# Meta-token attention rearranged over PSUM banks, with its small tiles resized, and the multi-scale pooling weights, in the two-block hybrid kernel

A Trainium2 kernel in Tile, reviewed for correctness before it was run.

## The reference

~~~python
import jax
import jax.numpy as jnp
from jax import lax
import numpy as np
import math
import jax, jax.numpy as jnp
D_MODEL = 1024
BATCH = 1
SEQ = 256
DEPTH = 2
CHUNK = 64
N_META = 16
N_HEADS_A = 8
HEAD_DIM = 64
D_A = N_HEADS_A * HEAD_DIM
N_IDX_HEADS = 8
IDX_DIM = HEAD_DIM
TOPK_MAX = 256
POOL_WINDOWS = (2, 4, 8, 16)
N_POOL_GROUPS = len(POOL_WINDOWS)
D_B = D_MODEL // 2
POOL_GROUP_DIM = D_B // N_POOL_GROUPS
Q_BLOCK = 128
ROPE_THETA = 10000.0
EPS = 1e-6
NEG_INF = -1e30
IN_WIDTHS = (D_A, HEAD_DIM, HEAD_DIM, D_A, D_B, D_B, N_IDX_HEADS * IDX_DIM, IDX_DIM, N_IDX_HEADS, 2 * D_MODEL)
D_IN = sum(IN_WIDTHS)
def rms_norm(x, g):
    xf = x.astype(jnp.float32)
    y = xf * lax.rsqrt(jnp.mean(xf * xf, axis=-1, keepdims=True) + EPS)
    return (y * g.astype(jnp.float32)).astype(x.dtype)
def rope_tables(length, dim):
    inv_freq = 1.0 / (ROPE_THETA ** (jnp.arange(0, dim, 2, dtype=jnp.float32) / dim))
    ang = jnp.arange(length, dtype=jnp.float32)[:, None] * inv_freq[None, :]
    ang = jnp.concatenate([ang, ang], axis=-1)
    return jnp.cos(ang), jnp.sin(ang)
def apply_rope(x, cos, sin):
    half = x.shape[-1] // 2
    xf = x.astype(jnp.float32)
    rot = jnp.concatenate([-xf[..., half:], xf[..., :half]], axis=-1)
    return (xf * cos + rot * sin).astype(x.dtype)
def chunk_id(pos):
    return jnp.where(pos < N_META, 0, 1 + (pos - N_META) // CHUNK)
def indexer_sparse_attention(q, k, v, q_idx, k_idx, w_idx, k_top):
    B, T = q.shape[0], q.shape[1]
    n_blk = -(-T // Q_BLOCK)
    t_pad = n_blk * Q_BLOCK
    def to_blocks(a):
        a = jnp.pad(a, [(0, 0), (0, t_pad - T)] + [(0, 0)] * (a.ndim - 2))
        return jnp.moveaxis(a.reshape((B, n_blk, Q_BLOCK) + a.shape[2:]), 1, 0)
    key_chunk = chunk_id(jnp.arange(T))
    query_chunk = chunk_id(jnp.arange(t_pad)).reshape(n_blk, Q_BLOCK)
    k_idx_f = k_idx.astype(jnp.float32)
    idx_scale = (N_IDX_HEADS ** -0.5) * (IDX_DIM ** -0.5)
    attn_scale = HEAD_DIM ** -0.5
    gather = jax.vmap(lambda table, ids: table[ids])
    def one_block(args):
        qb, qib, wib, qcb = args
        s = jnp.einsum('bqhd,bkd->bqhk', qib.astype(jnp.float32), k_idx_f)
        score = jnp.einsum('bqhk,bqh->bqk', jax.nn.relu(s), wib.astype(jnp.float32) * idx_scale)
        visible = key_chunk[None, :] <= qcb[:, None]
        score = jnp.where(visible[None], score, NEG_INF)
        _, sel = lax.top_k(score, k_top)
        valid = key_chunk[sel] <= qcb[None, :, None]
        kg = gather(k, sel)
        vg = gather(v, sel)
        logits = jnp.einsum('bqhd,bqkd->bqhk', qb, kg).astype(jnp.float32) * attn_scale
        logits = jnp.where(valid[:, :, None, :], logits, NEG_INF)
        p = jax.nn.softmax(logits, axis=-1).astype(vg.dtype)
        return jnp.einsum('bqhk,bqkd->bqhd', p, vg)
    out = lax.map(one_block, (to_blocks(q), to_blocks(q_idx), to_blocks(w_idx), query_chunk))
    return jnp.moveaxis(out, 0, 1).reshape(B, t_pad, N_HEADS_A, HEAD_DIM)[:, :T]
def multiscale_pool(u, pool_w, pool_b, pool_s):
    B, T, C = u.shape
    G = POOL_GROUP_DIM
    uf = u.astype(jnp.float32)
    cs = jnp.concatenate([jnp.zeros((B, 1, C), jnp.float32), jnp.cumsum(uf, axis=1)], axis=1)
    t1 = jnp.arange(1, T + 1, dtype=jnp.float32)
    means = []
    for g, w in enumerate(POOL_WINDOWS):
        csg = cs[..., g * G:(g + 1) * G]
        lag = jnp.concatenate([jnp.zeros((B, w, G), jnp.float32), csg[:, :T + 1 - w]], axis=1)
        cnt = jnp.minimum(t1, float(w))
        means.append((csg[:, 1:] - lag[:, 1:]) / cnt[None, :, None])
    pooled = (jnp.concatenate(means, axis=-1) - uf).astype(u.dtype).reshape(B, T, N_POOL_GROUPS, G)
    mixed = jnp.einsum('btgc,gcd->btgd', pooled, pool_w) + pool_b.reshape(N_POOL_GROUPS, G)
    return mixed.reshape(B, T, C) * pool_s
def hybrid_layer(x, norm_g, w_in, qn_g, kn_g, pool_w, pool_b, pool_s, w_a, w_b, w_out, cos, sin, k_top):
    B, T, _ = x.shape
    h = rms_norm(x, norm_g)
    proj = jnp.einsum('btd,de->bte', h, w_in)
    q, k, v, gate_a, u_b, gate_b, q_idx, k_idx, w_idx, merge = jnp.split(
        proj, np.cumsum(IN_WIDTHS)[:-1].tolist(), axis=-1)
    cos_h, sin_h = cos[:, None, :], sin[:, None, :]
    q = apply_rope(rms_norm(q.reshape(B, T, N_HEADS_A, HEAD_DIM), qn_g), cos_h, sin_h)
    k = apply_rope(rms_norm(k, kn_g), cos, sin)
    q_idx = apply_rope(q_idx.reshape(B, T, N_IDX_HEADS, IDX_DIM), cos_h, sin_h)
    k_idx = apply_rope(k_idx, cos, sin)
    attn = indexer_sparse_attention(q, k, v, q_idx, k_idx, w_idx, k_top).reshape(B, T, D_A)
    y_a = jnp.einsum('bte,ed->btd', attn * jax.nn.silu(gate_a), w_a)
    pooled = multiscale_pool(u_b, pool_w, pool_b, pool_s)
    y_b = jnp.einsum('bte,ed->btd', pooled * jax.nn.silu(gate_b), w_b)
    g_a, g_b = jnp.split(jax.nn.sigmoid(merge), 2, axis=-1)
    return x + jnp.einsum('btd,de->bte', g_a * y_a + g_b * y_b, w_out)
def first_inputs(seed: int = 0) -> dict:
    key = jax.random.key(seed)
    ks = jax.random.split(key, 12)
    def nrm(k, shape, scale):
        return scale * jax.random.normal(k, shape, jnp.float32)
    return {
        'x': nrm(ks[0], (BATCH, SEQ, D_MODEL), 1.0),
        'meta_tokens': nrm(ks[1], (N_META, D_MODEL), 1.0),
        'norm_gain': 1.0 + nrm(ks[2], (DEPTH, D_MODEL), 0.05),
        'w_in': nrm(ks[3], (DEPTH, D_MODEL, D_IN), D_MODEL ** -0.5),
        'q_norm_gain': 1.0 + nrm(ks[4], (DEPTH, HEAD_DIM), 0.05),
        'k_norm_gain': 1.0 + nrm(ks[5], (DEPTH, HEAD_DIM), 0.05),
        'pool_w': nrm(ks[6], (DEPTH, N_POOL_GROUPS, POOL_GROUP_DIM, POOL_GROUP_DIM), POOL_GROUP_DIM ** -0.5),
        'pool_b': nrm(ks[7], (DEPTH, D_B), 0.02),
        'pool_scale': 1.0 + nrm(ks[8], (DEPTH, D_B), 0.1),
        'w_branch_a': nrm(ks[9], (DEPTH, D_A, D_MODEL), D_A ** -0.5),
        'w_branch_b': nrm(ks[10], (DEPTH, D_B, D_MODEL), D_B ** -0.5),
        'w_out': nrm(ks[11], (DEPTH, D_MODEL, D_MODEL), D_MODEL ** -0.5),
    }
def first_block(x, meta_tokens, norm_gain, w_in, q_norm_gain, k_norm_gain, pool_w, pool_b, pool_scale,
              w_branch_a, w_branch_b, w_out):
    B, S, _ = x.shape
    k_top = min(TOPK_MAX, S // 4)
    meta = jnp.broadcast_to(meta_tokens.astype(x.dtype)[None], (B, N_META, D_MODEL))
    h = jnp.concatenate([meta, x], axis=1)
    T = S + N_META
    cos, sin = rope_tables(T, HEAD_DIM)
    for l in range(DEPTH):
        h = hybrid_layer(h, norm_gain[l], w_in[l], q_norm_gain[l], k_norm_gain[l], pool_w[l], pool_b[l],
                         pool_scale[l], w_branch_a[l], w_branch_b[l], w_out[l], cos, sin, k_top)
    return h[:, N_META:]
DEPTH_2 = 1
MEM_LEN = 256
D_FF = 2816
FFN_RES_WEIGHT = 0.5
CONV_A_WIDTH = D_MODEL
CONV_A_K = 3
SSM_D_INNER = 2 * D_MODEL
SSM_HEAD_DIM = 64
SSM_HEADS = SSM_D_INNER // SSM_HEAD_DIM
SSM_GROUPS = 4
SSM_STATE = 128
SSM_CONV_K = 4
SSM_CHUNK = 128
SSM_CONV_CH = SSM_D_INNER + 2 * SSM_GROUPS * SSM_STATE
XATTN_HEADS = 4
XATTN_HEAD_DIM = D_MODEL // XATTN_HEADS
XATTN_SCALE = 1.0 / math.sqrt(XATTN_HEAD_DIM)
IN_SIZES = (CONV_A_WIDTH, CONV_A_WIDTH, CONV_A_WIDTH,
            SSM_D_INNER, SSM_CONV_CH, SSM_HEADS,
            D_MODEL, D_MODEL)
D_IN_PROJ = sum(IN_SIZES)
IN_SPLITS = tuple(int(v) for v in np.cumsum(IN_SIZES)[:-1])
def rmsnorm(x, g):
    xf = x.astype(jnp.float32)
    y = xf * lax.rsqrt(jnp.mean(xf * xf, axis=-1, keepdims=True) + EPS)
    return (y * g.astype(jnp.float32)).astype(x.dtype)
def swiglu(u, w_gate_up, w_down):
    gate, up = jnp.split(u @ w_gate_up, 2, axis=-1)
    return (jax.nn.silu(gate) * up) @ w_down
def causal_dwconv(x, w):
    k, c = w.shape
    return lax.conv_general_dilated(
        x, w[:, None, :].astype(x.dtype), window_strides=(1,),
        padding=[(k - 1, 0)], dimension_numbers=('NWC', 'WIO', 'NWC'),
        feature_group_count=c)
def short_conv_branch(b_gate, c_gate, v, conv_w, w_out):
    return (b_gate * causal_dwconv(c_gate * v, conv_w)) @ w_out
def ssd_chunked(xh, dt, a, bm, cm):
    b, s, h, p = xh.shape
    g, n = bm.shape[-2:]
    k = h // g
    l = SSM_CHUNK
    c = s // l
    x = (xh.astype(jnp.float32) * dt[..., None]).reshape(b, c, l, g, k, p)
    la = (dt * a).reshape(b, c, l, g, k).transpose(0, 1, 3, 4, 2)
    acs = jnp.cumsum(la, axis=-1)
    bc = bm.astype(jnp.float32).reshape(b, c, l, g, n)
    cc = cm.astype(jnp.float32).reshape(b, c, l, g, n)
    seg = acs[..., :, None] - acs[..., None, :]
    causal = jnp.tril(jnp.ones((l, l), dtype=bool))
    decay = jnp.exp(jnp.where(causal, seg, -jnp.inf))
    cb = jnp.einsum('bclgn,bcsgn->bcgls', cc, bc)
    y_diag = jnp.einsum('bcgls,bcgkls,bcsgkp->bclgkp', cb, decay, x)
    decay_to_end = jnp.exp(acs[..., -1:] - acs)
    states = jnp.einsum('bclgn,bcgkl,bclgkp->bcgkpn', bc, decay_to_end, x)
    chunk_decay = jnp.exp(acs[..., -1])
    def step(carry, inp):
        st, dec = inp
        return carry * dec[..., None, None] + st, carry
    init = jnp.zeros((b, g, k, p, n), jnp.float32)
    _, prev = lax.scan(step, init, (jnp.moveaxis(states, 1, 0), jnp.moveaxis(chunk_decay, 1, 0)))
    prev = jnp.moveaxis(prev, 0, 1)
    y_off = jnp.einsum('bclgn,bcgkpn,bcgkl->bclgkp', cc, prev, jnp.exp(acs))
    return (y_diag + y_off).reshape(b, s, h, p)
def mamba2_branch(z, xbc, dt_raw, conv_w, conv_b, dt_bias, a_log, d_skip, norm_g, w_out):
    xbc = jax.nn.silu(causal_dwconv(xbc, conv_w) + conv_b.astype(xbc.dtype))
    xs, bm, cm = jnp.split(xbc, (SSM_D_INNER, SSM_D_INNER + SSM_GROUPS * SSM_STATE), axis=-1)
    b, s, _ = xs.shape
    xh = xs.reshape(b, s, SSM_HEADS, SSM_HEAD_DIM)
    dt = jax.nn.softplus(dt_raw.astype(jnp.float32) + dt_bias.astype(jnp.float32))
    a = -jnp.exp(a_log.astype(jnp.float32))
    y = ssd_chunked(xh, dt, a,
                    bm.reshape(b, s, SSM_GROUPS, SSM_STATE),
                    cm.reshape(b, s, SSM_GROUPS, SSM_STATE))
    y = y + d_skip.astype(jnp.float32)[:, None] * xh.astype(jnp.float32)
    yg = (y.reshape(b, s, SSM_D_INNER) * jax.nn.silu(z.astype(jnp.float32)))
    yg = yg.reshape(b, s, SSM_GROUPS, SSM_D_INNER // SSM_GROUPS)
    yg = yg * lax.rsqrt(jnp.mean(yg * yg, axis=-1, keepdims=True) + EPS)
    y = (yg.reshape(b, s, SSM_D_INNER) * norm_g.astype(jnp.float32)).astype(z.dtype)
    return y @ w_out
def memory_cross_attention(u, mem_n, w_q, w_kv, w_o):
    b, s, _ = u.shape
    m = mem_n.shape[1]
    q = (u @ w_q).reshape(b, s, XATTN_HEADS, XATTN_HEAD_DIM)
    k, v = jnp.split(mem_n @ w_kv, 2, axis=-1)
    k = k.reshape(b, m, XATTN_HEADS, XATTN_HEAD_DIM)
    v = v.reshape(b, m, XATTN_HEADS, XATTN_HEAD_DIM)
    scores = jnp.einsum('bshd,bmhd->bhsm', q, k).astype(jnp.float32) * XATTN_SCALE
    probs = jax.nn.softmax(scores, axis=-1).astype(v.dtype)
    o = jnp.einsum('bhsm,bmhd->bshd', probs, v).reshape(b, s, D_MODEL)
    return o @ w_o
def second_inputs(seed: int = 0) -> dict:
    key = jax.random.key(seed)
    ks = iter(jax.random.split(key, 40))
    def w(shape, fan_in):
        return jax.random.normal(next(ks), shape, jnp.float32) * (fan_in ** -0.5)
    def gain(shape):
        return 1.0 + 0.02 * jax.random.normal(next(ks), shape, jnp.float32)
    L = DEPTH_2
    x = jax.random.normal(next(ks), (BATCH, SEQ, D_MODEL), jnp.float32)
    mem = jax.random.normal(next(ks), (BATCH, MEM_LEN, D_MODEL), jnp.float32)
    dt0 = jnp.exp(jax.random.uniform(next(ks), (L, SSM_HEADS), jnp.float32,
                                     math.log(1e-3), math.log(1e-1)))
    dt_bias = dt0 + jnp.log(-jnp.expm1(-dt0))
    a_log = jnp.log(jax.random.uniform(next(ks), (L, SSM_HEADS), jnp.float32, 1.0, 16.0))
    return {
        "x": x,
        "mem": mem,
        "ffn1_norm": gain((L, D_MODEL)),
        "ffn1_w_gate_up": w((L, D_MODEL, 2 * D_FF), D_MODEL),
        "ffn1_w_down": w((L, D_FF, D_MODEL), D_FF),
        "mix_norm": gain((L, D_MODEL)),
        "w_in": w((L, D_MODEL, D_IN_PROJ), D_MODEL),
        "conv_a_w": w((L, CONV_A_K, CONV_A_WIDTH), CONV_A_K),
        "w_out_a": w((L, CONV_A_WIDTH, D_MODEL), CONV_A_WIDTH),
        "ssm_conv_w": w((L, SSM_CONV_K, SSM_CONV_CH), SSM_CONV_K),
        "ssm_conv_b": 0.02 * jax.random.normal(next(ks), (L, SSM_CONV_CH), jnp.float32),
        "ssm_dt_bias": dt_bias,
        "ssm_a_log": a_log,
        "ssm_d": gain((L, SSM_HEADS)),
        "ssm_norm": gain((L, SSM_D_INNER)),
        "w_out_ssm": w((L, SSM_D_INNER, D_MODEL), SSM_D_INNER),
        "w_mix_out": w((L, D_MODEL, D_MODEL), D_MODEL),
        "xattn_norm": gain((L, D_MODEL)),
        "mem_norm": gain((L, D_MODEL)),
        "w_q": w((L, D_MODEL, D_MODEL), D_MODEL),
        "w_kv": w((L, D_MODEL, 2 * D_MODEL), D_MODEL),
        "w_o_x": w((L, D_MODEL, D_MODEL), D_MODEL),
        "ffn2_norm": gain((L, D_MODEL)),
        "ffn2_w_gate_up": w((L, D_MODEL, 2 * D_FF), D_MODEL),
        "ffn2_w_down": w((L, D_FF, D_MODEL), D_FF),
        "final_norm": gain((D_MODEL,)),
    }
def second_block(x, mem, ffn1_norm, ffn1_w_gate_up, ffn1_w_down, mix_norm, w_in, conv_a_w,
              w_out_a, ssm_conv_w, ssm_conv_b, ssm_dt_bias, ssm_a_log, ssm_d, ssm_norm,
              w_out_ssm, w_mix_out, xattn_norm, mem_norm, w_q, w_kv, w_o_x,
              ffn2_norm, ffn2_w_gate_up, ffn2_w_down, final_norm):
    h = x
    for i in range(DEPTH_2):
        h = h + FFN_RES_WEIGHT * swiglu(rmsnorm(h, ffn1_norm[i]), ffn1_w_gate_up[i], ffn1_w_down[i])
        u = rmsnorm(h, mix_norm[i])
        proj = u @ w_in[i]
        a_b, a_c, a_v, z, xbc, dt_raw, g_a, g_b = jnp.split(proj, IN_SPLITS, axis=-1)
        y_a = short_conv_branch(a_b, a_c, a_v, conv_a_w[i], w_out_a[i])
        y_b = mamba2_branch(z, xbc, dt_raw, ssm_conv_w[i], ssm_conv_b[i], ssm_dt_bias[i],
                            ssm_a_log[i], ssm_d[i], ssm_norm[i], w_out_ssm[i])
        merged = jax.nn.sigmoid(g_a) * y_a + jax.nn.sigmoid(g_b) * y_b
        h = h + merged @ w_mix_out[i]
        h = h + memory_cross_attention(rmsnorm(h, xattn_norm[i]), rmsnorm(mem, mem_norm[i]),
                                       w_q[i], w_kv[i], w_o_x[i])
        h = h + FFN_RES_WEIGHT * swiglu(rmsnorm(h, ffn2_norm[i]), ffn2_w_gate_up[i], ffn2_w_down[i])
    return rmsnorm(h, final_norm)
def setup_inputs(seed=0):
    out = dict(first_inputs(seed))
    for name, value in second_inputs(seed + 1).items():
        if name != "x":
            out[name + "_2"] = value
    return out
def reference(
    x, meta_tokens, norm_gain, w_in, q_norm_gain, k_norm_gain, pool_w, pool_b, pool_scale,
    w_branch_a, w_branch_b, w_out, mem_2, ffn1_norm_2, ffn1_w_gate_up_2, ffn1_w_down_2,
    mix_norm_2, w_in_2, conv_a_w_2, w_out_a_2, ssm_conv_w_2, ssm_conv_b_2, ssm_dt_bias_2,
    ssm_a_log_2, ssm_d_2, ssm_norm_2, w_out_ssm_2, w_mix_out_2, xattn_norm_2, mem_norm_2, w_q_2,
    w_kv_2, w_o_x_2, ffn2_norm_2, ffn2_w_gate_up_2, ffn2_w_down_2, final_norm_2,
):
    x = first_block(
        x, meta_tokens, norm_gain, w_in, q_norm_gain, k_norm_gain, pool_w, pool_b, pool_scale,
        w_branch_a, w_branch_b, w_out,
    )
    return second_block(
        x, mem_2, ffn1_norm_2, ffn1_w_gate_up_2, ffn1_w_down_2, mix_norm_2, w_in_2, conv_a_w_2,
        w_out_a_2, ssm_conv_w_2, ssm_conv_b_2, ssm_dt_bias_2, ssm_a_log_2, ssm_d_2, ssm_norm_2,
        w_out_ssm_2, w_mix_out_2, xattn_norm_2, mem_norm_2, w_q_2, w_kv_2, w_o_x_2, ffn2_norm_2,
        ffn2_w_gate_up_2, ffn2_w_down_2, final_norm_2,
    )
_drawn_inputs = setup_inputs
def setup_inputs(seed=0):
    import zlib
    import numpy as np
    out = dict(_drawn_inputs(seed))
    spreads = {}
    factors = {'q_norm_gain': 7.481,
     'k_norm_gain': 7.002,
     'pool_b': 4.183,
     'ffn1_norm_2': 5.935,
     'mix_norm_2': 2.935,
     'ssm_conv_b_2': 4.957,
     'ssm_d_2': 64.0,
     'ssm_norm_2': 26.652,
     'xattn_norm_2': 8.0,
     'mem_norm_2': 8.0,
     'ffn2_norm_2': 22.948,
     'final_norm_2': 7.928}
    for name, (base, spread) in spreads.items():
        noise = np.random.default_rng([zlib.crc32(name.encode()), seed]).standard_normal(out[name].shape)
        drawn = base * np.exp(spread * noise) if base else spread * noise
        out[name] = jnp.asarray(drawn.astype(out[name].dtype))
    for name, factor in factors.items():
        out[name] = (out[name] * factor).astype(out[name].dtype)
    return out
~~~

## The kernel before

This version failed with a data race:

~~~text
PsumBankConflict: PSUM bank conflict (core 0): PE WRITE(aux_198_1031) and the earlier PE WRITE(aux_198_1031) both use PSUM bank 6, partitions 0-31, and nothing orders them: the earlier instruction is PE instruction #341 and engine PE is only synchronized with PE instructions through #336. PSUM collision: two Tensor Engine matmuls from different row tiles (stationary operands at SBUF partitions 0 and 64, tiling mode 64x32) write the same PSUM bank quadrant (partitions 0-15 and 0-15) without ordering. The PE array runs different row tiles of one tiling mode concurrently; on trn2 this is NRT error 1004 (PSUM_COLLISION) at 4 or more fp32 columns per matmul and silently wrong sums at 1-2 columns. Order the two with a semaphore wait, or put them on different banks. (neuron-cc's scheduler fences such pairs, in a pass concourse does not run; Tile serializes the accesses to each PSUM bank.)
Prior Instruction I-1032 :  PE Matmult out=[dt.float32@aux_198_1031_set:[[128, 16], [1, 16]]] in=[dt.float32@kk_41_255_set+272:[[544, 64], [1, 16]], dt.float32@t_122_574_set:[[1088, 64], [1, 16]]] start_tensor_calc=True stop_tensor_calc=True tile_size=(64, 32) tile_position=(0, 0) 
Current Instruction I-1033 :  PE Matmult out=[dt.float32@aux_198_1031_set+16:[[128, 16], [1, 16]]] in=[dt.float32@kk_41_255_set+35088:[[544, 64], [1, 16]], dt.float32@t_122_574_set+69632:[[1088, 64], [1, 16]]] start_tensor_calc=True stop_tensor_calc=True tile_size=(64, 32) tile_position=(64, 0) 
~~~

Parts that the change does not touch are left out, as marked.

~~~python
import math
from contextlib import ExitStack
import numpy as np
import concourse.bass as bass
import concourse.tile as tile
from concourse import mybir
from concourse._compat import with_exitstack
F32 = mybir.dt.float32
F32R = mybir.dt.float32r
BF16 = mybir.dt.bfloat16
I32 = mybir.dt.int32
AF = mybir.ActivationFunctionType
OP = mybir.AluOpType
AX = mybir.AxisListType
P = 128
D = 1024
S = 256
META = 16
T = S + META
HD = 64
EPS = 1e-6
NEG = -1e30
MARK = -3.0e38
MAGIC = 1597463007.0
FF = 2816
NFF = FF // P
AHEAD = 3
PARTS = 3
VEC = {}
# ... lines 30 to 38 left out
NVEC = _n
CST = {}
_n = 0
for _name, _w in (("ident", P), ("upper", P), ("later", P), ("perm", P), ("ones", 1), ("half", 2), ("cos", T),
                  ("sin", T), ("icnt", 4 * META), ("sel", 5 * P)):
    CST[_name] = (_n, _n + _w)
    _n += _w
NCST = _n
def plan():
# ... lines 48 to 55 left out
    for i in range(4):
        out += [("oa", i, 16), ("os", 2 * i, 16), ("os", 2 * i + 1, 16)]
    out += [("mx", i, 16) for i in range(4)]
    out += [("kv", i, 16) for i in range(8)]
    out += [("wq", i, 16) for i in range(4)]
# ... lines 61 to 65 left out
def tile_hybrid_stack(ctx: ExitStack, tc: tile.TileContext, a: dict, out: bass.AP):
    nc = tc.nc
    V, A, G, PE = nc.vector, nc.scalar, nc.gpsimd, nc.tensor
    cp = ctx.enter_context(tc.tile_pool(name="cp", bufs=1))
    wp = ctx.enter_context(tc.tile_pool(name="wp", bufs=2))
    tp = ctx.enter_context(tc.tile_pool(name="tp", bufs=21))
    sp = ctx.enter_context(tc.tile_pool(name="sp", bufs=4))
    sm = ctx.enter_context(tc.tile_pool(name="sm", bufs=4))
    dp = ctx.enter_context(tc.tile_pool(name="dp", bufs=1, space=bass.MemoryType.DRAM))
    pm = ctx.enter_context(tc.tile_pool(name="pm", bufs=2, space=bass.MemoryType.PSUM))
    pa = ctx.enter_context(tc.tile_pool(name="pa", bufs=4, space=bass.MemoryType.PSUM))
# ... lines 77 to 80 left out
    def t4(n=T, dt=F32, b=4):
        return tp.tile([P, b, n], dt, tag="t", name=nm("t"))
    def aux(shape):
        return pa.tile(shape, F32, tag="aux", name=nm("aux"))
    def pair():
        return pm.tile([P, 2, 512], F32, tag="pair", name=nm("pair"))
    def small(n, dt=F32):
        return sm.tile([P, n], dt, tag=f"sm{n}", name=nm("sm"))
    hT = cp.tile([P, 8, T], F32, name="hT")
    nc.sync.dma_start(hT, a["xT"])
    vec = cp.tile([P, NVEC], F32, name="vec")
    nc.scalar.dma_start(vec, a["vec"])
    cst = cp.tile([P, NCST], F32, name="cst")
# ... lines 94 to 108 left out
    def load_w():
        i = st["load"]
        name, j, n = tiles[i]
        w = wp.tile([P, 16, P], F32, tag="w", name=nm("w"), bufs=AHEAD)
# ... lines 113 to 115 left out
    def split_w():
# ... lines 117 to 120 left out
        hi = wp.tile([P, 8, P], F32R, tag="wh", name=nm("wh"), bufs=PARTS)
        lo = wp.tile([P, 8, P], F32R, tag="wl", name=nm("wl"), bufs=PARTS)
# ... lines 123 to 150 left out
    def quads(hi, lo, n=None, t0=0):
        return lambda k: (hi[k // 4][:, k % 4, t0:n], lo[k // 4][:, k % 4, t0:n])
    def split_x(hi, lo, src, scale=None):
        if scale is None:
            A.activation(hi, src, AF.Copy)
            V.tensor_sub(lo, src, hi.bitcast(F32))
        else:
            A.activation(hi, src, AF.Copy, scale=scale)
            V.scalar_tensor_tensor(lo, src, scale, hi.bitcast(F32), op0=OP.mult, op1=OP.subtract)
    def rsqrt(src, n, scale):
        x, t, y = small(n), small(n, I32), small(n, I32)
# ... lines 162 to 171 left out
        return y
    TILES1 = [(1, META, META, P), (2, META + P, META + P, P), (0, 0, 0, META)]
    TILES2 = [(0, 0, 0, P), (1, P, P, P)]
    class Norm:
        def __init__(self, h, n, tiles):
            self.h, self.n, self.tiles = h, n, tiles
            self.sq = [t4(n), t4(n)]
            self.stat = aux([P, 4])
            self.first = True
        def block(self, k):
            sq = self.sq[k // 4][:, k % 4]
            A.activation(sq, self.h[:, k], AF.Square)
            for col, s, _, _ in self.tiles:
                PE.matmul(self.stat[:, col:col + 1], sq[:, s:s + P], ones, start=self.first, stop=k == 7,
                          skip_group_check=True)
                self.first = False
        def bcast(self):
            n = len(self.tiles)
            r = rsqrt(self.stat[:, :n], n, 1.0 / D)
            b = aux([P, self.n])
            for col, _, s, m in self.tiles:
                PE.matmul(b[:, s:s + m], r[:m, col:col + 1].to_broadcast([m, P]), ident[:m, :m], start=True, stop=True)
            return b
        def split(self, g, hi, lo):
# ... lines 196 to 207 left out
    def mem_norm():
        m = [t4(S), t4(S)]
        mt = m
        for i in range(2):
            nc.scalar.dma_start(mt[i], a["memT"][:, 4 * i:4 * i + 4])
        class H:
            def __getitem__(self, ix):
                return mt[ix[1] // 4][:, ix[1] % 4]
        nrm = Norm(H(), S, TILES2)
        for k in range(8):
# ... lines 218 to 220 left out
        for k in range(8):
            x = sp.tile([P, S], F32, tag="s", name=nm("s"))
            V.scalar_tensor_tensor(x, mt[k // 4][:, k % 4], vv("mn", k), b, op0=OP.mult, op1=OP.mult)
            split_x(hi[k // 4][:, k % 4], lo[k // 4][:, k % 4], x)
        memx.extend((hi, lo))
        kT.extend((t4(S), t4(S)))
        vM.extend((tp.tile([P, D], F32, tag="t", name=nm("t")), tp.tile([P, D], F32, tag="t", name=nm("t"))))
    def kv_step(i):
        hi, lo = memx
        ps = pair()
        if i < 4:
            for m in range(2):
                product(ps[:, m, :S], "kv", quads(hi, lo), 8)
            A.activation(kT[i // 2][:, 2 * (i % 2):2 * (i % 2) + 2], ps[:, :, :S], AF.Copy)
        else:
            c = 256 * (i - 4)
            for k in range(8):
                ws = [block("kv"), block("kv")]
                for mt in range(2):
                    xh, xl = [x[k // 4][:, k % 4, mt * P:(mt + 1) * P] for x in (hi, lo)]
                    for w, x in ((0, xh), (0, xl), (1, xh)):
                        PE.matmul(ps[:, mt, :S], x, wide(ws, w), start=k == 0 and w == 0 and x is xh,
                                  stop=k == 7 and w == 1)
            for mt in range(2):
                A.activation(vM[mt][:, c:c + 256], ps[:, mt, :S], AF.Copy)
    ident_b = cp.tile([P, P], BF16, name="ident_b")
    V.tensor_copy(ident_b, ident)
    def rope(dst, raw, ps, nb, t0, scale_ps=None):
        n = T - t0
        for i in range(nb):
            PE.matmul(ps[:, i, :n], perm, raw[:, i, t0:], start=True, stop=True)
        t1 = sp.tile([P, 2, T], F32, tag="r", name=nm("r"), bufs=4)
        c = cos[:, None, t0:].to_broadcast([P, nb, n])
        s = sin[:, None, t0:].to_broadcast([P, nb, n])
        G.tensor_mul(t1[:, :nb, t0:], raw[:, :nb, t0:], c)
        t2 = sp.tile([P, 2, T], F32, tag="r", name=nm("r"), bufs=4)
# ... lines 257 to 262 left out
    def layer(l, nrm):
        t0 = META if l else 0
        NQ = T - t0
        xh, xl = two(), two()
        xn = nrm.split(f"ng{l}", xh, xl)
        wvx = cp.tile([P, 8, 72], F32, tag="wvx", name=nm("wvx"))
        nc.scalar.dma_start(wvx, a["wvx"][l])
        wpl = cp.tile([P, 4, P], F32, tag="wpl", name=nm("wpl"))
        nc.scalar.dma_start(wpl, a["wpool"][l])
        qg = small(1)
        V.tensor_scalar(qg, vv(f"qn{l}"), HD ** -0.5, None, op0=OP.mult)
        def project(s):
            ps = pair()
            for m in range(2):
                product(ps[:, m, :T - s], f"in{l}", quads(xh, xl, T, s), 8)
            return ps
        ps = project(0)
        raw_k = sp.tile([P, 2, T], F32, tag="rk", name=nm("rk"), bufs=1)
        A.activation(raw_k[:, 0], ps[:, 0, :T], AF.Copy)
        A.activation(raw_k[:, 1], ps[:, 1, :T], AF.Copy, scale=vv(f"kn{l}"))
        sq_k = sp.tile([P, T], F32, tag="s", name=nm("s"))
        A.activation(sq_k, ps[:, 1, :T], AF.Square)
        kk = cp.tile([P, 2, T], F32, tag="kk", name=nm("kk"))
        qst = aux([P, 3, 10])
        for col, s, _, _ in TILES1:
            PE.matmul(qst[:, col, 8:10], sq_k[:, s:s + P], half, start=True, stop=True)
        pv = aux([P, 3, 72])
        for col, _, s, m in TILES1:
            for k in range(8):
                PE.matmul(pv[:m, col], xn[k // 4][:, k % 4, s:s + m], wvx[:, k], start=k == 0, stop=k == 7)
        vt = cp.tile([P, 3, 72], F32, tag="vt", name=nm("vt"))
        A.activation(vt[:, 1:], pv[:, 1:], AF.Copy)
        A.activation(vt[:META, 0], pv[:META, 0], AF.Copy)
        wx = cp.tile([P, 2, 8], F32, tag="wx", name=nm("wx"))
        V.tensor_scalar(wx, vt[:, 1:, HD:], (8 ** -0.5) * (HD ** -0.5), None, op0=OP.mult)
        rope(kk, raw_k, pair(), 1, 0)
        qi = t4()
        for i in range(2):
            ps = project(t0)
            raw = sp.tile([P, 2, T], F32, tag="raw", name=nm("raw"), bufs=2)
            A.activation(raw[:, :, t0:], ps[:, :, :NQ], AF.Copy)
            rope(qi[:, 2 * i:2 * i + 2], raw, pair(), 2, t0)
        mb = {}
        def choose(qt):
            s0, nk, vis = META + P * (qt - 1), META + P * qt, META + P * qt - 64
            acc = sp.tile([P, T], F32, tag="acc", name=nm("acc"), bufs=2)
            for h in range(8):
                o = 64 * (h % 2)
                sc = aux([P, T])
                PE.matmul(sc[:, :nk], qi[o:o + 64, h // 2, s0:s0 + P], kk[o:o + 64, 0, :nk], start=True, stop=True)
                r = sp.tile([P, T], F32, tag="s", name=nm("s"))
                A.activation(r[:, :nk], sc[:, :nk], AF.Relu)
                wcol = wx[:, qt - 1, h:h + 1]
                if h == 0:
                    V.tensor_scalar(acc[:, :nk], r[:, :nk], wcol, None, op0=OP.mult)
                else:
                    V.scalar_tensor_tensor(acc[:, :nk], r[:, :nk], wcol, acc[:, :nk], op0=OP.mult, op1=OP.add)
            V.memset(acc[:64, vis:nk], NEG)
            for _ in range(8):
                m8 = small(8)
                V.max(out=m8, in_=acc[:, :nk])
                V.match_replace(out=acc[:, :nk], in_to_replace=m8, in_values=acc[:, :nk], imm_value=MARK)
            b = cp.tile([P, T], BF16, tag=f"mb{qt}", name=nm("mb"))
            V.tensor_scalar(b[:, :nk], acc[:, :nk], MARK, NEG, op0=OP.not_equal, op1=OP.mult)
            V.memset(b[:64, vis:nk], NEG)
            mb[qt] = b
        choose(1)
        choose(2)
        q = t4()
        raws = []
        for i in range(2):
            ps = project(t0)
            raw = sp.tile([P, 2, T], F32, tag="raw", name=nm("raw"), bufs=2)
            A.activation(raw[:, :, t0:], ps[:, :, :NQ], AF.Copy, scale=qg)
            sq = sp.tile([P, 2, T], F32, tag="r", name=nm("r"), bufs=4)
            A.activation(sq[:, :, t0:], ps[:, :, :NQ], AF.Square)
            for col, s, _, _ in TILES1:
                if t0 and col == 0:
                    continue
                for b in range(2):
                    j = 2 * (2 * i + b)
                    PE.matmul(qst[:, col, j:j + 2], sq[:, b, s:s + P], half, start=True, stop=True)
            raws.append(raw)
        qs = small(30)
        qf = qst.rearrange("p c j -> p (c j)")
        if t0:
            V.memset(qs[:, :8], 1.0)
            V.tensor_copy(qs[:, 8:], qf[:, 8:])
        else:
            V.tensor_copy(qs, qf)
        rq = rsqrt(qs, 30, 1.0 / HD).rearrange("p (c j) -> p c j", j=10)
        rp = aux([10, T])
        for col, _, s, m in TILES1:
            PE.matmul(rp[:, s:s + m], rq[:m, col], ident[:m, :m], start=True, stop=True)
        rT = cp.tile([10, T], F32, tag="rT", name=nm("rT"))
        V.tensor_copy(rT, rp)
        def heads(o, b, s):
            PE.matmul(o[:, :T - s], sel[:10, b * P:(b + 1) * P], rT[:, s:], start=True, stop=True)
        b = pair()
        heads(b[:, 0], 4, 0)
        rope(kk[:, 1:2], raw_k[:, 1:2], pair(), 1, 0, b)
        for i in range(2):
            b = pair()
            for j in range(2):
                heads(b[:, j], 2 * i + j, t0)
            rope(q[:, 2 * i:2 * i + 2], raws[i], pair(), 2, t0, b)
        def gate():
            g = t4()
            for i in range(2):
                ps = project(t0)
                th = sp.tile([P, 2, T], F32, tag="r", name=nm("r"), bufs=4)
                A.activation(th[:, :, :NQ], ps[:, :, :NQ], AF.Tanh, scale=0.5)
                V.scalar_tensor_tensor(g[:, 2 * i:2 * i + 2, t0:], th[:, :, :NQ], 1.0, ps[:, :, :NQ], op0=OP.add, op1=OP.mult)
            return g
        ga = gate()
        gb = gate()
        at_h, at_l = t4(dt=F32R), t4(dt=F32R)
        def attend(qt):
            s0, nk = META + P * (qt - 1), META + P * qt
            po = aux([P, 4, P])
            for e in range(2):
                p4 = t4()
                for i in range(4):
                    lg = aux([P, T])
                    PE.matmul(lg[:, :nk], q[64 * e:64 * e + 64, i, s0:s0 + P], kk[64 * e:64 * e + 64, 1, :nk],
                              start=True, stop=False)
                    PE.matmul(lg[:, :nk], ident_b, mb[qt][:, :nk], start=False, stop=True)
                    mx, su, rs = small(1), small(1), small(1)
                    V.tensor_reduce(out=mx, in_=lg[:, :nk], axis=AX.X, op=OP.max, negate=True)
                    A.activation(p4[:, i, :nk], lg[:, :nk], AF.Exp, bias=mx, accum_out=su)
                    V.reciprocal(rs, su)
                    V.tensor_scalar(p4[:, i, :nk], p4[:, i, :nk], rs, None, op0=OP.mult)
                for c in range(qt + 1):
                    s, m = (0, META) if c == 0 else (META + P * (c - 1), P)
                    pt = aux([P, 4, P])
                    for i in range(4):
                        PE.transpose(pt[:m, i], p4[:, i, s:s + m], ident)
                    ptt = sp.tile([P, 4, P], F32, tag="ptt", name=nm("ptt"), bufs=3)
                    (A.copy if c % 2 else V.tensor_copy)(ptt[:m], pt[:m])
                    PE.matmul(po[64 * e:64 * e + 64], vt[:m, c, :HD], ptt[:m], start=c == 0, stop=c == qt)
            x = t4(P)
            V.tensor_mul(x, po, ga[:, :, s0:s0 + P])
            split_x(at_h[:, :, s0:s0 + P], at_l[:, :, s0:s0 + P], x)
        def attend_meta():
            lg = aux([META, 8, META])
            for h in range(8):
                o = 64 * (h % 2)
                PE.matmul(lg[:, h], q[o:o + 64, h // 2, :META], kk[o:o + 64, 1, :META], start=True, stop=True)
            mx = sm.tile([META, 8], F32, tag="mm", name=nm("mm"))
            V.tensor_reduce(out=mx, in_=lg, axis=AX.X, op=OP.max)
            p = sm.tile([META, 8, META], F32, tag="mp", name=nm("mp"))
            bc = lambda x: x[:, :, None].to_broadcast([META, 8, META])
            V.tensor_tensor(out=p, in0=lg, in1=bc(mx), op=OP.subtract)
            A.activation(p, p, AF.Exp)
            su = sm.tile([META, 8], F32, tag="mm", name=nm("mm"))
            V.tensor_reduce(out=su, in_=p, axis=AX.X, op=OP.add)
            rs = sm.tile([META, 8], F32, tag="mm", name=nm("mm"))
            V.reciprocal(rs, su)
            V.tensor_mul(p, p, bc(rs))
            pt = aux([META, 8, META])
            for h in range(8):
                PE.transpose(pt[:, h], p[:, h], ident[:META, :META])
            ptt = sm.tile([META, 4, 2, META], F32, tag="mt", name=nm("mt"))
            V.tensor_copy(ptt, pt.rearrange("p (i e) t -> p i e t", e=2))
            po = aux([P, 4, META])
            for e in range(2):
                PE.matmul(po[64 * e:64 * e + 64], vt[:META, 0, :HD], ptt[:, :, e], start=True, stop=True)
            x = sm.tile([P, 4, META], F32, tag="mx", name=nm("mx"))
            V.tensor_mul(x, po, ga[:, :, :META])
            split_x(at_h[:, :, :META], at_l[:, :, :META], x)
        if not t0:
            attend_meta()
        attend(1)
        attend(2)
        u = t4()
        for i in range(2):
            ps = project(0)
            A.activation(u[:, 2 * i:2 * i + 2], ps[:, :, :T], AF.Copy)
        sums = u
        pooled = t4()
        for j in range(4):
            w = 1 << j
            nx = t4()
            G.tensor_add(nx[:, j:, w:], sums[:, j:, w:], sums[:, j:, :T - w])
            G.tensor_copy(nx[:, j:, :w], sums[:, j:, :w])
            V.tensor_mul(pooled[:, j, :META], nx[:, j, :META], icnt[:, j])
            V.tensor_sub(pooled[:, j, :META], pooled[:, j, :META], u[:, j, :META])
            V.scalar_tensor_tensor(pooled[:, j, META:], nx[:, j, META:], 1.0 / w, u[:, j, META:], op0=OP.mult,
                                   op1=OP.subtract)
            sums = nx
        bs = t4()
        bs_h, bs_l = t4(dt=F32R), t4(dt=F32R)
        for g in range(4):
            pp = aux([P, T])
            PE.matmul(pp[:, :NQ], wpl[:, g], pooled[:, g, t0:], start=True, stop=True)
            V.scalar_tensor_tensor(bs[:, g, t0:], pp[:, :NQ], vv(f"pb{l}", g), gb[:, g, t0:], op0=OP.add, op1=OP.mult)
            split_x(bs_h[:, g, t0:], bs_l[:, g, t0:], bs[:, g, t0:], vv(f"ps{l}", g))
        tm = [t4() for _ in range(4)]
        for i in range(8):
            ps = project(t0)
            A.activation(tm[i // 2][:, 2 * (i % 2):2 * (i % 2) + 2, :NQ], ps[:, :, :NQ], AF.Tanh, scale=0.5)
        z_h, z_l = [t4(dt=F32R), t4(dt=F32R)], [t4(dt=F32R), t4(dt=F32R)]
        for i in range(4):
            zz = sp.tile([P, 2, T], F32, tag="zz", name=nm("zz"), bufs=2)
            for m in range(2):
                ps = pair()
                product(ps[:, 0, :NQ], f"yab{l}", quads([at_h], [at_l], T, t0), 4)
                product(ps[:, 1, :NQ], f"yab{l}", quads([bs_h], [bs_l], T, t0), 4)
                j = 2 * i + m
                ya = sp.tile([P, 2, T], F32, tag="r", name=nm("r"), bufs=4)
                V.scalar_tensor_tensor(ya[:, 0, :NQ], tm[j // 4][:, j % 4, :NQ], 1.0, ps[:, 0, :NQ], op0=OP.add, op1=OP.mult)
                V.scalar_tensor_tensor(ya[:, 1, :NQ], tm[2 + j // 4][:, j % 4, :NQ], 1.0, ps[:, 1, :NQ], op0=OP.add, op1=OP.mult)
                V.tensor_add(zz[:, m, :NQ], ya[:, 0, :NQ], ya[:, 1, :NQ])
            k = 2 * (i % 2)
            split_x(z_h[i // 2][:, k:k + 2, :NQ], z_l[i // 2][:, k:k + 2, :NQ], zz[:, :, :NQ])
        nxt = Norm(hT, T, TILES1) if l == 0 else Norm(hT[:, :, META:], S, TILES2)
        for i in range(4):
            ps = pair()
            for m in range(2):
                j = 2 * i + m
                product(ps[:, m, :NQ], f"out{l}", quads(z_h, z_l, NQ), 8)
                V.scalar_tensor_tensor(hT[:, j, t0:], ps[:, m, :NQ], 0.25, hT[:, j, t0:], op0=OP.mult, op1=OP.add)
                nxt.block(j)
        return nxt
    nrm = Norm(hT, T, TILES1)
    for k in range(8):
        nrm.block(k)
    nrm = layer(0, nrm)
    nrm = layer(1, nrm)
    h = hT[:, :, META:]
    def ffn(nrm, g, gu, dn):
        xh, xl = two(S), two(S)
        nrm.split(g, xh, xl)
        ah = [t4(S, F32R) for _ in range(6)]
        al = [t4(S, F32R) for _ in range(6)]
        for i in range(NFF // 2):
            ps = pair()
            o = [ps[:, b].rearrange("p (m t) -> p m t", m=2) for b in range(2)]
            for b in range(2):
                for m in range(2):
                    product(o[b][:, m], gu, quads(xh, xl), 8)
            th = sp.tile([P, 2, S], F32, tag="r", name=nm("r"), bufs=4)
            A.activation(th, o[0], AF.Tanh, scale=0.5)
            sg = sp.tile([P, 2, S], F32, tag="r", name=nm("r"), bufs=4)
            V.scalar_tensor_tensor(sg, th, 1.0, o[0], op0=OP.add, op1=OP.mult)
            ac = sp.tile([P, 2, S], F32, tag="zz", name=nm("zz"), bufs=2)
            V.tensor_mul(ac, sg, o[1])
            j, k = i // 2, 2 * (i % 2)
            split_x(ah[j][:, k:k + 2], al[j][:, k:k + 2], ac)
        nxt = Norm(h, S, TILES2)
        for j in range(8):
            ps = pair()
            product(ps[:, 0, :S], dn, quads(ah, al), NFF)
            V.scalar_tensor_tensor(h[:, j], ps[:, 0, :S], 0.25, h[:, j], op0=OP.mult, op1=OP.add)
            nxt.block(j)
        return nxt
    nrm = ffn(nrm, "ffn1", "gu1", "dn1")
    xh, xl = two(S), two(S)
    wdt = cp.tile([P, 8, 32], F32, name="wdt")
    nc.scalar.dma_start(wdt, a["wdt"])
    xn = nrm.split("mix", xh, xl)
    def project2():
        ps = pair()
        o = ps[:, 0].rearrange("p (m t) -> p m t", m=2)
        for m in range(2):
            product(o[:, m], "in2", quads(xh, xl), 8)
        return o
    def conv4(c0):
        y, r = t4(S), t4(S)
        for i in range(2):
            o = project2()
            for m in range(2):
                c, b = c0 + 2 * i + m, 2 * i + m
                A.activation(y[:, b], o[:, m], AF.Identity, bias=vv("cb", c), scale=vv("cs", 24 * 3 + c))
                for s in range(1, 4):
                    V.scalar_tensor_tensor(y[:, b, s:], o[:, m, :S - s], vv("cs", 24 * (3 - s) + c), y[:, b, s:],
                                           op0=OP.mult, op1=OP.add)
        A.activation(r, y, AF.Tanh, scale=0.5)
        V.scalar_tensor_tensor(y.rearrange("p b t -> p (b t)"), r.rearrange("p b t -> p (b t)"), 1.0,
                               y.rearrange("p b t -> p (b t)"), op0=OP.add, op1=OP.mult)
        return y
    pd = aux([P, 2, 32])
    for c in range(2):
        for k in range(8):
            PE.matmul(pd[:, c], xn[k // 4][:, k % 4, c * P:(c + 1) * P], wdt[:, k], start=k == 0, stop=k == 7)
    dsh = [P, 2, 32]
    def dtile(tag):
        return cp.tile(dsh, F32, tag=tag, name=nm(tag))
    raw, ex, dt = dtile("dt0"), dtile("dt1"), dtile("dt2")
    u1, zz, lg = dtile("dt3"), dtile("dt4"), dtile("dt5")
    dtb = vec[:, VEC["dtb"][0]:VEC["dtb"][1]][:, None, :].to_broadcast(dsh)
    V.tensor_add(raw, pd, dtb)
    V.scalar_tensor_tensor(ex, raw, -1.0, raw, op0=OP.mult, op1=OP.min)
    ea = cp.tile([P, 32], F32, name="ea")
    A.activation(ea, vec[:, VEC["alog"][0]:VEC["alog"][1]], AF.Exp)
    A.activation(ex, ex, AF.Exp)
    V.tensor_scalar(u1, ex, 1.0, None, op0=OP.add)
    A.activation(lg, u1, AF.Ln)
    V.tensor_scalar(u1, u1, -1.0, None, op0=OP.add)
    V.tensor_scalar(zz, u1, 0.0, None, op0=OP.is_equal)
    V.tensor_add(u1, u1, zz)
    V.tensor_add(lg, lg, zz)
    V.reciprocal(u1, u1)
    V.tensor_mul(ex, ex, u1)
    V.tensor_mul(ex, ex, lg)
    V.scalar_tensor_tensor(dt.rearrange("p c h -> p (c h)"), raw.rearrange("p c h -> p (c h)"), 0.0,
                           ex.rearrange("p c h -> p (c h)"), op0=OP.max, op1=OP.add)
    la, dts, nac = dtile("dt6"), dtile("dt7"), dtile("dt8")
    for c in range(2):
        V.scalar_tensor_tensor(la[:, c], dt[:, c], -1.0, ea, op0=OP.mult, op1=OP.mult)
    V.tensor_scalar(dts, dt, 0.125, None, op0=OP.mult)
    acs_d = dp.tile([2, 32, P], F32, name="acs_d")
    pc = aux([32, 2, P])
    for c in range(2):
        PE.matmul(pc[:, c], la[:, c], upper, start=True, stop=True)
    acsT = cp.tile([32, 2, P], F32, name="acsT")
    V.tensor_copy(acsT, pc)
    nc.gpsimd.dma_start(acs_d.rearrange("c h t -> h c t"), acsT)
    pn = aux([P, 3, 32])
    for c in range(2):
        PE.matmul(pn[:, c], upper, la[:, c], start=True, stop=True)
    PE.matmul(pn[:, 2], later, la[:, 0], start=True, stop=True)
    V.tensor_scalar(nac, pn[:, :2], -1.0, None, op0=OP.mult)
    dte = cp.tile([P, 32], F32, name="dte")
    A.activation(dte, pn[:, 2], AF.Exp)
    dh = cp.tile([P, 16], F32, name="dh")
    V.tensor_scalar(dh, vv("sd", 0, 16), 0.5, None, op0=OP.mult)
    sn = cp.tile([P, 16], F32, name="sn")
# ... lines 591 to 594 left out
    for g in range(4):
        for c in range(2):
            ps = aux([P, P])
            PE.matmul(ps, Bm[:, g, c * P:(c + 1) * P], Cm[:, g, c * P:(c + 1) * P], start=True, stop=True)
            V.tensor_mul(cbm[:, g, c * P:(c + 1) * P], ps, upper)
    yst = aux([P, 2, 4])
    ygs = []
    def ssd(g, xs):
        xd = tp.tile([P, 2, 8, HD], F32, tag="t", name=nm("t"))
        for c in range(2):
            pt = aux([P, 4, P])
            for i in range(4):
                PE.transpose(pt[:, i], xs[:, i, c * P:(c + 1) * P], ident)
            V.tensor_tensor(out=xd[:, c], in0=pt.rearrange("p i (e d) -> p (i e) d", e=2),
                            in1=dts[:, c, 8 * g:8 * g + 8, None].to_broadcast([P, 8, HD]), op=OP.mult)
        mt = []
        for c in range(2):
            ab = tp.tile([P, 8, P], F32, tag="t", name=nm("t"))
            nc.gpsimd.dma_start(ab, bass.AP(tensor=acs_d.tensor, offset=acs_d.offset + (c * 32 + 8 * g) * P,
                                            ap=[[0, P], [P, 8], [1, P]]))
            de = tp.tile([P, 8, P], F32, tag="t", name=nm("t"))
            for i in range(8):
                V.tensor_scalar(de[:, i], ab[:, i], nac[:, c, 8 * g + i:8 * g + i + 1], 0.0, op0=OP.add, op1=OP.min)
            A.activation(de, de, AF.Exp)
            V.tensor_tensor(out=de, in0=de, in1=cbm[:, g, None, c * P:(c + 1) * P].to_broadcast([P, 8, P]), op=OP.mult)
            mt.append(de)
        A.activation(ab, ab, AF.Exp)
        V.tensor_tensor(out=ab, in0=ab, in1=Cm[:, g, None, P:].to_broadcast([P, 8, P]), op=OP.mult)
        pb = aux([P, P])
        PE.transpose(pb, Bm[:, g, :P], ident)
        bt = sp.tile([P, P], F32, tag="bt", name=nm("bt"), bufs=1)
        A.copy(bt, pb)
        xe = sp.tile([P, 8, HD], F32, tag="zz", name=nm("zz"), bufs=2)
        V.tensor_tensor(out=xe, in0=xd[:, 0], in1=dte[:, 8 * g:8 * g + 8, None].to_broadcast([P, 8, HD]), op=OP.mult)
        pst = aux([P, 512])
        PE.matmul(pst, bt, xe, start=True, stop=True)
        prev = sp.tile([P, 8, HD], F32, tag="zz", name=nm("zz"), bufs=2)
        A.copy(prev.rearrange("p h d -> p (h d)"), pst)
        ps = pair()
        o = ps.rearrange("p b (m t) -> p (b m) t", m=2)
        for i in range(4):
            for e in range(2):
                hh = 2 * i + e
                q0 = 64 * e
                PE.matmul(o[q0:q0 + 64, i, :P], xd[:, 0, hh], mt[0][:, hh], start=True, stop=True)
                PE.matmul(o[q0:q0 + 64, i, P:], xd[:, 1, hh], mt[1][:, hh], start=True, stop=False)
                PE.matmul(o[q0:q0 + 64, i, P:], prev[:, hh], ab[:, hh], start=False, stop=True)
        for i in range(4):
            V.scalar_tensor_tensor(xs[:, i], xs[:, i], dh[:, 4 * g + i:4 * g + i + 1], o[:, i], op0=OP.mult, op1=OP.add)
# ... lines 644 to 648 left out
    for g in range(4):
        xs = ygs[g]
        sz = t4(S)
        for i in range(2):
            o = project2()
            th = sp.tile([P, 2, S], F32, tag="r", name=nm("r"), bufs=4)
# ... lines 655 to 663 left out
    for g in range(4):
        b = aux([P, S])
        for c in range(2):
            PE.matmul(b[:, c * P:(c + 1) * P], ry[:, 4 * c + g:4 * c + g + 1].to_broadcast([P, P]), ident,
                      start=True, stop=True)
        hi, lo = t4(S, F32R), t4(S, F32R)
        for i in range(4):
# ... lines 671 to 675 left out
    for i in range(4):
        o = project2()
        cg = sp.tile([P, 2, S], F32, tag="r", name=nm("r"), bufs=4)
        A.activation(cg, o, AF.Copy)
        o = project2()
        pr = sp.tile([P, 2, S], F32, tag="raw", name=nm("raw"), bufs=2)
        V.tensor_mul(pr, cg, o)
        cv = sp.tile([P, 2, S], F32, tag="zz", name=nm("zz"), bufs=2)
# ... lines 684 to 698 left out
    for i in range(4):
        ps = pair()
        o = [ps[:, b].rearrange("p (m t) -> p m t", m=2) for b in range(2)]
        for m in range(2):
# ... lines 703 to 706 left out
        y1 = sp.tile([P, 2, S], F32, tag="r", name=nm("r"), bufs=4)
        V.scalar_tensor_tensor(y1, tg[i // 2][:, k:k + 2], 1.0, o[0], op0=OP.add, op1=OP.mult)
        y2 = sp.tile([P, 2, S], F32, tag="r", name=nm("r"), bufs=4)
# ... lines 710 to 712 left out
    def out_proj(name, x, scale, fill):
        xh, xl = x
        nxt = Norm(h, S, TILES2)
        for i in range(4):
            ps = pair()
            for m in range(2):
                j = 2 * i + m
# ... lines 720 to 725 left out
    def fill3():
        mem_norm()
        for i in range(8):
            kv_step(i)
    nrm = out_proj("mx", (zh, zl), 0.5, fill3)
    xh, xl = two(S), two(S)
    nrm.split("xn", xh, xl)
    qT = [t4(S), t4(S)]
    for i in range(4):
        ps = pair()
        o = ps[:, 0].rearrange("p (m t) -> p m t", m=2)
        for m in range(2):
# ... lines 738 to 740 left out
    for hd in range(4):
        pT = t4(S, b=2)
        pt = aux([P, 2, S])
        p = sp.tile([P, 2, S], F32, tag="raw", name=nm("raw"), bufs=2)
        for c in range(2):
            lg = aux([P, S])
            for i in range(2):
                b = 2 * hd + i
                PE.matmul(lg, qT[b // 4][:, b % 4, c * P:(c + 1) * P], kT[b // 4][:, b % 4], start=i == 0, stop=i == 1)
            mx, su, rs = small(1), small(1), small(1)
            V.tensor_reduce(out=mx, in_=lg, axis=AX.X, op=OP.max, negate=True)
            A.activation(p[:, c], lg, AF.Exp, bias=mx, accum_out=su)
            V.reciprocal(rs, su)
            V.tensor_scalar(p[:, c], p[:, c], rs, None, op0=OP.mult)
            for m in range(2):
                PE.transpose(pt[:, m, c * P:(c + 1) * P], p[:, c, m * P:(m + 1) * P], ident)
        A.activation(pT, pt, AF.Copy)
        po = aux([P, 2, S])
        for i in range(2):
            for m in range(2):
                c = 256 * hd + P * i
                PE.matmul(po[:, i], vM[m][:, c:c + P], pT[:, m], start=m == 0, stop=m == 1)
        k = 2 * (hd % 2)
        split_x(oh[hd // 2][:, k:k + 2], ol[hd // 2][:, k:k + 2], po)
    nrm = out_proj("wo", (oh, ol), 1.0, None)
    nrm = ffn(nrm, "ffn2", "gu2", "dn2")
    b = nrm.bcast()
    for i in range(4):
        y = sp.tile([P, 2, S], F32, tag="zz", name=nm("zz"), bufs=2)
# ... lines 770 to 780 left out
def _constants():
# ... lines 782 to 788 left out
    put("later", i[:, None] > i[None, :])
    src = i // HD * HD + (i % HD + HD // 2) % HD
    put("perm", i[:, None] == src[None, :])
    put("ones", 1.0)
    put("half", i[:, None] // HD == np.arange(2)[None, :])
    inv = (1.0 / (np.float32(10000.0) ** (np.arange(0, HD, 2, dtype=np.float32) / np.float32(HD)))).astype(np.float32)
    ang = np.arange(T, dtype=np.float32)[None, :] * inv[i % (HD // 2)][:, None]
    put("cos", np.cos(ang))
    put("sin", np.where(i[:, None] % HD < HD // 2, -1.0, 1.0) * np.sin(ang))
    t = np.arange(1, META + 1)
    put("icnt", np.concatenate([1.0 / np.minimum(t, w) for w in (2, 4, 8, 16)])[None, :])
    col = np.arange(5 * P)
    put("sel", i[:, None] == (2 * (col // P) + col % P // HD)[None, :])
    return c
def _arrays(i):
# ... lines 804 to 822 left out
    put("cb", _fp(i["ssm_conv_b_2"][0]))
    put("sd", _fp(np.repeat(i["ssm_d_2"][0], HD)))
    put("sn", _fp(i["ssm_norm_2"][0]))
    put("xn", _fp(i["xattn_norm_2"][0]))
# ... lines 827 to 831 left out
    r["vec"] = v
    blk = lambda s, n: [s + P * j for j in range(n)]
    wvx, wpool = [], []
    for l in range(2):
        w = i["w_in"][l]
        o = dict(zip(("q", "k", "v", "ga", "ub", "gb", "qi", "ki", "wi", "mg"),
                     np.cumsum([0, 512, 64, 64, 512, 512, 512, 512, 64, 8])))
        dup = lambda s: np.concatenate([np.arange(s, s + HD)] * 2)
        cols = np.concatenate(
            [dup(o["ki"]), dup(o["k"])]
# ... lines 842 to 846 left out
        r[f"out{l}"] = _pack(i["w_out"][l], blk(0, 8), 2)
        vx = np.concatenate([w[:, o["v"]:o["v"] + HD], w[:, o["wi"]:o["wi"] + 8]], 1)
        wvx.append(vx.reshape(8, P, 72).transpose(1, 0, 2))
        wpool.append(i["pool_w"][l].transpose(1, 0, 2))
# ... lines 851 to 867 left out
    r["os"] = _pack(i["w_out_ssm_2"][0], blk(0, 8), 1)
    r["mx"] = _pack(i["w_mix_out_2"][0], blk(0, 8), 2)
    r["wq"] = _pack(i["w_q_2"][0], blk(0, 8), 2)
    kv = _pack(i["w_kv_2"][0], blk(0, 16), 2)
# ... lines 872 to 875 left out
def kernel(**inputs):
# ... lines 877 to 880 left out
    aps = {k: nc.dram_tensor(f"in_{k}", x.shape, mybir.dt.from_np(x.dtype), kind="ExternalInput").ap()
           for k, x in arrays.items()}
    out = nc.dram_tensor("out_0", (P, 8, S), F32, kind="ExternalOutput").ap()
# ... lines 884 to 889 left out
~~~

## The change

The meta-token attention runs its eight 64-row logit matmuls from two row tiles of the PE array. The change gives each row tile its own PSUM bank: one `pair()` tile holds the even heads in bank 0 and the odd heads in bank 1. The softmax, the transposes and the value product then work in parity-major head order. The pooling step also scales each running window sum by `0.5 / w`, since a step with shift `w` yields a window of `2 * w` rows.

~~~diff
--- before.py
+++ after.py
@@ -403,32 +403,35 @@
             x = t4(P)
             V.tensor_mul(x, po, ga[:, :, s0:s0 + P])
             split_x(at_h[:, :, s0:s0 + P], at_l[:, :, s0:s0 + P], x)
         def attend_meta():
-            lg = aux([META, 8, META])
+            pl = pair()
+            lg = pl[:META, :, :4 * META].rearrange("p e (i t) -> p e i t", i=4)
             for h in range(8):
                 o = 64 * (h % 2)
-                PE.matmul(lg[:, h], q[o:o + 64, h // 2, :META], kk[o:o + 64, 1, :META], start=True, stop=True)
+                PE.matmul(lg[:, h % 2, h // 2], q[o:o + 64, h // 2, :META], kk[o:o + 64, 1, :META], start=True, stop=True)
             mx = sm.tile([META, 8], F32, tag="mm", name=nm("mm"))
-            V.tensor_reduce(out=mx, in_=lg, axis=AX.X, op=OP.max)
-            p = sm.tile([META, 8, META], F32, tag="mp", name=nm("mp"))
-            bc = lambda x: x[:, :, None].to_broadcast([META, 8, META])
-            V.tensor_tensor(out=p, in0=lg, in1=bc(mx), op=OP.subtract)
+            p = sm.tile([META, 8, META], F32, tag="mp", name=nm("mp"), bufs=1)
+            bc = lambda x, n: x[:, :, None].to_broadcast([META, n, META])
+            for e in range(2):
+                r = slice(4 * e, 4 * e + 4)
+                V.tensor_reduce(out=mx[:, r], in_=lg[:, e], axis=AX.X, op=OP.max)
+                V.tensor_tensor(out=p[:, r], in0=lg[:, e], in1=bc(mx[:, r], 4), op=OP.subtract)
             A.activation(p, p, AF.Exp)
             su = sm.tile([META, 8], F32, tag="mm", name=nm("mm"))
             V.tensor_reduce(out=su, in_=p, axis=AX.X, op=OP.add)
             rs = sm.tile([META, 8], F32, tag="mm", name=nm("mm"))
             V.reciprocal(rs, su)
-            V.tensor_mul(p, p, bc(rs))
+            V.tensor_mul(p, p, bc(rs, 8))
             pt = aux([META, 8, META])
             for h in range(8):
                 PE.transpose(pt[:, h], p[:, h], ident[:META, :META])
-            ptt = sm.tile([META, 4, 2, META], F32, tag="mt", name=nm("mt"))
-            V.tensor_copy(ptt, pt.rearrange("p (i e) t -> p i e t", e=2))
+            ptt = sm.tile([META, 8, META], F32, tag="mt", name=nm("mt"), bufs=1)
+            V.tensor_copy(ptt, pt)
             po = aux([P, 4, META])
             for e in range(2):
-                PE.matmul(po[64 * e:64 * e + 64], vt[:META, 0, :HD], ptt[:, :, e], start=True, stop=True)
-            x = sm.tile([P, 4, META], F32, tag="mx", name=nm("mx"))
+                PE.matmul(po[64 * e:64 * e + 64], vt[:META, 0, :HD], ptt[:, 4 * e:4 * e + 4], start=True, stop=True)
+            x = sm.tile([P, 4, META], F32, tag="mx", name=nm("mx"), bufs=1)
             V.tensor_mul(x, po, ga[:, :, :META])
             split_x(at_h[:, :, :META], at_l[:, :, :META], x)
         if not t0:
             attend_meta()
@@ -446,9 +449,9 @@
             G.tensor_add(nx[:, j:, w:], sums[:, j:, w:], sums[:, j:, :T - w])
             G.tensor_copy(nx[:, j:, :w], sums[:, j:, :w])
             V.tensor_mul(pooled[:, j, :META], nx[:, j, :META], icnt[:, j])
             V.tensor_sub(pooled[:, j, :META], pooled[:, j, :META], u[:, j, :META])
-            V.scalar_tensor_tensor(pooled[:, j, META:], nx[:, j, META:], 1.0 / w, u[:, j, META:], op0=OP.mult,
+            V.scalar_tensor_tensor(pooled[:, j, META:], nx[:, j, META:], 0.5 / w, u[:, j, META:], op0=OP.mult,
                                    op1=OP.subtract)
             sums = nx
         bs = t4()
         bs_h, bs_l = t4(dt=F32R), t4(dt=F32R)
~~~

## The check

The check is the build for the chip, then a run in the instruction-level simulator with its race detector on. The run must end, and the outputs must be finite and agree with the reference within bounds. The ways it can end:

A. it passes
B. a data race: two accesses to the same memory (SBUF, PSUM or DRAM) that nothing orders, a PSUM bank conflict among them
C. a semaphore race: a wait that different increments can meet, or an increment or clear that is not ordered with a wait and can change what the wait sees
D. deadlock or hang: instructions wait on each other for ever, whether the build finds the cycle, the simulator stops, or the run times out
E. NaN or inf turns up in an output or on the way
F. wrong values: finite, but they differ from the reference by more than the check allows
G. a read of memory that was never written or still holds another tile's data, or an access out of bounds
H. the build refuses the kernel: no space, an operand or instruction that the hardware rules do not allow, or a check of the builder such as low-precision accumulation
I. the chip stops the program with an error

## The review, before the run

**Logit banks.** The earlier failure was two matmuls of mode 64x32, with stationary operands at partitions 0 and 64, writing one bank quadrant.
- `pair()` is `[P, 2, 512]` F32, so each `[:, e]` is exactly 2 KiB, which is one bank.
- `pl[:META, :, :4 * META]` rearranges to `[16, 2, 4, 16]`, and `lg[:, h % 2, h // 2]` sends o=0 to bank 0 and o=64 to bank 1.
- Each bank now sees a single row tile. The PSUM page of the Trainium skill describes the hazard for different row tiles in one bank (measured for one bank and quadrant), so this conflict is gone.
- Every group is one matmul with `start=True, stop=True`, so no second start can disturb an open sum.

**Head order.** Head h = 2i+e sits at index 4e+i of `p`, `pt` and `ptt`.
- The value matmul reads `ptt[:, 4 * e:4 * e + 4]` and writes `po[64 * e:64 * e + 64]` as `[64, 4, 16]`. Block i, half e is the layout of `q` and `ga`.
- `bc(mx[:, r], 4)` and `bc(rs, 8)` match their operands. All 128 logits per row are written before they are read.

**Slots.**
- `pm` takes 2×2 banks and `pa` 4×1, so all eight are used, as before.
- `pl` follows the gate pairs in its tag. It needs only `q` and `kk`, and no gate needs anything from `attend_meta`, so there is no cycle.
- The next pair user waits for the vector reads of `lg`.
- `mp`, `mt` and `mx` drop to `bufs=1`. `attend_meta` runs once, under `if not t0`, and each tag is allocated once there. Tag `mm` holds three tiles in four slots.

**Other partial-row matmuls.**
- `choose` gives each head its own `sc`. Reuse of a bank passes through the Relu read.
- `attend` writes `lg` with a 64-row tile at 64·e, then with the full-array `ident_b` product. These are different tiling modes with overlapping rows, not two row tiles of one mode.
- The `po` accumulation mixes K=16 and K=128, always from row 0. The halves e=0 and e=1 lie in different quadrants.
- `heads`, `rp` and `bcast` all start at row 0.
- In `ssd` every contraction is 128 deep. The start and accumulate pair for the second chunk is adjacent within its quadrants.

**Pooling.** With `w = 1 << j`, `nx` holds windows 2, 4, 8 and 16, so the mean is `nx * 0.5 / w`. The first 16 rows use `icnt`, which is built from (2, 4, 8, 16). Both parts now agree with the reference, where `1.0 / w` doubled the mean.

**Other numerics.**
- Each gate carries a factor of 2 and each tanh merge another 2, cancelled by 0.25.
- The SSM's three doubled factors are cancelled by `dts = dt * 0.125`, and its skip by 0.5.
- The mask adds 0 or -1e30 in bf16, so no 0·inf arises.
- In layer 1, `qst[:, 0, :8]` is not written. `V.memset(qs[:, :8], 1.0)` and the copy from column 8 avoid reading it.

**Least trust.** The simulator stopped at PE instruction 341. By count that falls just after the q rope of layer 0, so everything later in execution has no run behind it.
- The broadcast read of `acs_d` through a hand-built `bass.AP` relies on the DRAM tile being tracked through `acs_d.tensor`. It reuses the tile's own handle, so tracking is likely.
- The left-out packing and norm code could still hold a wrong value.
- Large q and k gains make the softmax sharp, so a top-64 flip would show. The three-product float32r split should keep that rare.

Chances: A 0.62, B 0.11, C 0.01, D 0.03, E 0.03, F 0.13, G 0.03, H 0.03, I 0.01.

Forecast: A

## The result

The version passed the check.

## Why

**Logit banks.** The failing run settles what was wrong.
- I-1032 writes `aux_198_1031_set` at offset 0 from `kk` offset 272. I-1033 writes offset +16 from `kk` offset 35088 = 64·544 + 272, which is partition 64.
- With 16 columns per head, these are h = 0 and h = 1. They are two row tiles of mode 64x32 writing one bank quadrant, with nothing ordering them.
- The change does not order them. It separates them with `lg[:, h % 2, h // 2]` on `pl = pair()`. That tile is `[P, 2, 512]` in F32, so each middle index is 512·4 B = 2 KiB, one whole bank.
- `o = 64 * (h % 2)` has the same parity as the bank index, so among these eight matmuls each bank sees one row tile. The passing run reported no conflict there.
- Indexing by `h // 4` instead would again put h = 0 and h = 1 in one bank. So would a compact `[META, 2, 4, META]` aux tile of 512 B. Neither was run.

**Head order.** Head 2i+e now sits at 4e+i through `p`, `pt` and `ptt`, and the value matmul reads `ptt[:, 4 * e:4 * e + 4]`. Keeping the old `"p (i e) t -> p i e t"` copy with its `ptt[:, :, e]` read would have given six of the eight heads the probabilities of other heads. Those rows feed layer 1's keys and pooling, so an error could reach the output. Not run.

**Value product.** Both `po` halves use row tile 0 (`vt[:META, 0, :HD]`) and write partitions 0–63 and 64–127. They share a bank but no quadrant and no second row tile.

**Slots.** The function runs only under `if not t0`, and `mp`, `mt` and `mx` are each allocated once there, so `bufs=1` leaves nothing to wait for. `pl` takes its slot in tag order after the four gate pairs. Their readers are the Tanh and the `scalar_tensor_tensor` in `gate`, which need nothing from `attend_meta`. The next pair to take that slot waits for the vector reads of `lg`; with two slots in the tag it need not be the very next pair.

**Pooling.** With `w = 1 << j`, the sum in `nx` spans 2w rows: 2, 4, 8, 16. Rows from META on have at least 17 predecessors counting themselves, so the divisor is 2w and the factor is `0.5 / w`. The old `1.0 / w` doubled the mean. The earlier run stopped at the race, so no run shows how far that would have moved the output.

**Unchanged neighbours.** `Norm.stat` keeps several columns open in one bank, but only its first matmul starts (`start=self.first`). `attend` mixes a 64-row tile with the full-array `ident_b` product in one bank, and the detector accepted it.

**Not settled.** No run isolates the three parts of the change. The margin to the bounds and the left-out lines are not visible.

## On a chip

No chip run is shown. By the skill's PSUM page, different row tiles must not access one bank at the same time (the error is measured for one bank and quadrant), and the split gives them different banks, so it should hold on trn2. The ScalarE page measures `exp` off by up to 165 ULP, and nothing shown says whether the simulator reproduces that, so the numerical margin on a chip, near-ties in the top-64 choice included, remains open.

## The review in hindsight

The forecast was right. The deciding step was "Each bank now sees a single row tile", reached by matching `h % 2` in the output index with `o = 64 * (h % 2)` and sizing a `pair()` half at 2 KiB. Following head 2i+e to 4e+i and checking `0.5 / w` against windows 2, 4, 8, 16 closed the main wrong-value suspicions.

Three small flaws remain.
- "The simulator stopped at PE instruction 341" misreads the message, which gives #341 to the earlier of the two matmuls.
- The claim that this "By count" falls just after the q rope shows no count and does not say what it assumes. If each eight-block `product` is 24 matmuls, 340 come before: 27 for the norm, 48+3+24+1 for the keys and values, 100+16 for the index, 108+3+2+8 for q and the rest of the key. That body is left out. The count also implies that the old logits ran ahead of the gates, which stand earlier in the code. The new `pl` cannot do that, being behind the gate pairs in its tag. The review stated the tag order but not this change of schedule.
- `Norm.stat`, with several open columns in one bank, was not examined, although a `start` on each column would have lost sums on the chip.

## What to carry to other kernels

When small matmuls of one tiling mode take their stationary operand from different partition halves and write the same quadrant, check that each row tile writes its own PSUM bank, or that something orders the writes; disjoint columns of one bank are not enough. When a fix reorders an axis to achieve this, follow the new order through every later tile to the last consumer. After a run that stopped early, check the code past the stopping point by arithmetic, since that run says nothing about it.
